# A change to a kernel

A Trainium2 kernel in Tile for eight cores. Each change is traced through the code before it is run; then its result is given, and at the end why.

## The inputs

From the reference program:

~~~python
D_MODEL = 1024
BATCH = 1
SEQ = 1024
DEPTH = 1
D_MIX = D_MODEL
HEAD_DIM = 128
GM_HEADS = 4
GM_WIDTH = GM_HEADS * HEAD_DIM
GM_CHUNK = 128
DN_HEADS = 4
DN_DK = 128
DN_DV = 128
DN_KEY = DN_HEADS * DN_DK
DN_VAL = DN_HEADS * DN_DV
DN_CHUNK = 64
CONV_W = 4
D_IN = 2 * GM_WIDTH + 2 * DN_KEY + 2 * DN_VAL + 2 * DN_HEADS
N_EXPERTS = 32
TOP_K = 4
D_FF = D_MODEL
SWIGLU_LIMIT = 7.0
SWIGLU_ALPHA = 1.702
MOE_BLOCK = 128
EPS = 1e-6
kernel_name = "hymba_gmlp_gdn_moe_layer"
_drawn_inputs = setup_float32
def setup_float32(seed: int = 0) -> dict:
    key = jax.random.key(0)
    ks = jax.random.split(key, 20)
    f32 = jnp.float32
    nrm = lambda k, shape, scale: jax.random.normal(k, shape, f32) * scale
    gain = lambda k, shape: 1.0 + 0.02 * jax.random.normal(k, shape, f32)
    dt = jnp.exp(jax.random.uniform(ks[8], (DEPTH, DN_HEADS), f32, np.log(1e-3), np.log(1e-1)))
    return {
        "x": nrm(ks[0], (BATCH, SEQ, D_MODEL), 1.0),
        "norm_mix_g": gain(ks[1], (DEPTH, D_MODEL)),
        "w_in": nrm(ks[2], (DEPTH, D_MODEL, D_IN), D_MODEL ** -0.5),
        "gm_norm_g": gain(ks[3], (DEPTH, GM_HEADS, HEAD_DIM)),
        "gm_ws": nrm(ks[4], (DEPTH, GM_HEADS, GM_CHUNK, GM_CHUNK), GM_CHUNK ** -0.5),
        "gm_bs": gain(ks[5], (DEPTH, GM_HEADS, GM_CHUNK)),
        "dn_conv_w": nrm(ks[6], (DEPTH, CONV_W, 3 * DN_KEY), CONV_W ** -0.5),
        "dn_a_log": jnp.log(jax.random.uniform(ks[7], (DEPTH, DN_HEADS), f32, 1.0, 16.0)),
        "dn_dt_bias": dt + jnp.log(-jnp.expm1(-dt)),
        "dn_norm_g": gain(ks[9], (DEPTH, DN_DV)),
        "w_out": nrm(ks[10], (DEPTH, D_MIX, D_MODEL), D_MIX ** -0.5),
        "norm_ffn_g": gain(ks[11], (DEPTH, D_MODEL)),
        "router_w": nrm(ks[12], (DEPTH, D_MODEL, N_EXPERTS), D_MODEL ** -0.5),
        "router_b": nrm(ks[13], (DEPTH, N_EXPERTS), 0.01),
        "exp_w_gu": nrm(ks[14], (DEPTH, N_EXPERTS, D_MODEL, 2 * D_FF), D_MODEL ** -0.5),
        "exp_b_gu": nrm(ks[15], (DEPTH, N_EXPERTS, 2 * D_FF), 0.01),
        "exp_w_down": nrm(ks[16], (DEPTH, N_EXPERTS, D_FF, D_MODEL), D_FF ** -0.5),
        "exp_b_down": nrm(ks[17], (DEPTH, N_EXPERTS, D_MODEL), 0.01),
        "final_norm_g": gain(ks[18], (D_MODEL,)),
    }
def setup_float32(seed=0):
    import zlib
    import numpy as np
    out = dict(_drawn_inputs(seed))
    spreads = {}
    factors = {'gm_norm_g': 2.924, 'exp_b_gu': 8.0, 'exp_b_down': 8.0, 'final_norm_g': 2.9}
    for name, (base, spread) in spreads.items():
        noise = np.random.default_rng([zlib.crc32(name.encode()), seed]).standard_normal(out[name].shape)
        drawn = base * np.exp(spread * noise) if base else spread * noise
        out[name] = __import__('jax').numpy.asarray(drawn.astype(out[name].dtype))
    for name, factor in factors.items():
        out[name] = (out[name] * factor).astype(out[name].dtype)
    return out
def setup_inputs():
    return {k: jnp.asarray(v).astype(jnp.bfloat16) for k, v in setup_float32(0).items()}
~~~

## The kernel

This version passes the check below. Parts that the changes do not touch are left out, as marked.

~~~python
import concourse.bass as bass
from concourse import mybir
from concourse.libnrt import PhysicalAddress, get_dma_mask_from_physical, logical_to_physical_core_id
F32 = mybir.dt.float32
BF = mybir.dt.bfloat16
U32 = mybir.dt.uint32
I32 = mybir.dt.int32
AF = mybir.ActivationFunctionType
OP = mybir.AluOpType
PSUM = bass.MemoryType.PSUM
GROUPS = [list(range(8))]
EPS = 1e-6
W = 256
NJ = W // 128
NEARLY = 5
NLATER = 3
TRASH = 1024
WARM = 16
def input_shard_spec():
    ax = ("core_a", "core_b", "hbm")
    return {
        "exp_w_gu": (None, ax, None, None),
        "exp_b_gu": (None, ax, None),
        "exp_w_down": (None, ax, None, None),
    }
def kernel(tc, ins, outs):
    nc = tc.nc
    out = outs[0]
    V, A, G, T, S = nc.vector, nc.scalar, nc.gpsimd, nc.tensor, nc.sync
# ... lines 30 to 33 left out
    hn_all = nc.dram_tensor("hn_all", [1024, 1024], BF)
    partial = [nc.dram_tensor(f"partial{n}", [1024 + 256, 512], BF) for n in range(2)]
    const_cm = tc.tile_pool(name="const", bufs=1)
    const = const_cm.__enter__()
    wpool_cm = tc.tile_pool(name="wexp", bufs=5)
    wpool = wpool_cm.__enter__()
    ps_cm = tc.tile_pool(name="ps", bufs=1, space=PSUM)
    psp = ps_cm.__enter__()
    turn = [0]
    def bank(i, shape, dt=F32):
        return psp.tile(shape, dt, name=f"bank{i}", tag=f"bank{i}")
    def ps(shape, dt=F32):
        turn[0] = (turn[0] + 1) % 8
        return bank(turn[0], shape, dt)
    def cst(shape, dt, name):
        return const.tile(shape, dt, name=name, tag=name)
    tables = {"switch": None, "used": []}
    def nosync(first, then):
        tc.add_manual_dep(then.ins, first.ins.name,
                          mybir.DependencyInfo(mybir.DependencyClass.NoSync, mybir.DependencyReason.DATA),
                          reason="activation table")
    def sync(first, then):
        tc.add_manual_dep(then.ins, first.ins.name,
                          mybir.DependencyInfo(mybir.DependencyClass.Sync, mybir.DependencyReason.DATA), reason="order")
    def table(name):
        sw = A.preload_act_table_set(name)
        for u in tables["used"]:
            nosync(u, sw)
        if tables["switch"] is not None:
            nosync(tables["switch"], sw)
        tables["switch"], tables["used"] = sw, []
    def act_fn(*args, **kw):
        r_ = A.activation(*args, **kw)
        nosync(tables["switch"], r_)
        tables["used"].append(r_)
        return r_
    epsc = cst([128, 1], F32, "epsc")
    V.memset(epsc[:], EPS)
    def rsqrt(out_, in_, scale):
        act_fn(out_, in_, AF.Ln, bias=epsc[0:out_.shape[0], :], scale=scale)
        return act_fn(out_, out_, AF.Exp, scale=-0.5)
    mhalf = cst([128, 4], F32, "mhalf")
    G.memset(mhalf[:], -0.5)
    def power(out_, in_):
        return G.tensor_tensor(out_, in_, mhalf[:, 0:in_.shape[1]], OP.pow)
    x = ins["x"]
    w3 = ins["w_in"][0].rearrange("(k p) c -> p k c", p=128)
    S1 = tc.tile_pool(name="s1", bufs=1)
    cur = [S1.__enter__()]
    def sb(shape, dt, name, tag=None, pool=None):
        return (pool or cur[0]).tile(shape, dt, name=name, tag=tag or name)
    mixers = cur[0]
    SE = tc.tile_pool(name="se", bufs=1, side="right")
    early = SE.__enter__()
    def se(shape, dt, name, tag=None):
        return early.tile(shape, dt, name=name, tag=tag or name)
# ... lines 90 to 125 left out
    id_bf = cst([128, 128], BF, "id_bf")
# ... lines 127 to 135 left out
    id_f = cst([128, 128], F32, "id_f")
# ... lines 137 to 150 left out
    def diagonals(i):
        for j in range(4):
            G.tensor_scalar(dg[:, i, j, :], id_bf[:], cw[:, 4 * i + j:4 * i + j + 1], 0.5 if i == 1 else None, OP.mult,
                            *([OP.mult] if i == 1 else []))
    for i in (1, 2, 0):
        diagonals(i)
    DD = [sb([128, 2, 2, 128], BF, f"DD{g2}") for g2 in range(2)]
# ... lines 158 to 170 left out
    pt = [bank(i, [128, 2, 4, 128], BF) for i in range(4)]
    for c in range(4):
# ... lines 173 to 180 left out
        if c % 2:
            for k in range(8):
                to, fr = xT[:, k, c * 128 - 125:c * 128 + 131], pt[k // 2][:, k % 2, c - 1:c + 1, :].rearrange("p c t -> p (c t)")
                if k % 2:
                    A.activation(to, fr, AF.Copy, scale=gmix[:, k:k + 1])
                else:
                    V.tensor_scalar(to, fr, gmix[:, k:k + 1], None, OP.mult)
        if c == 0:
            pth = bank(6, [128, 8, 4], BF)
            for k in range(8):
                T.transpose(pth[:, k, :], xh[:, k * 128:(k + 1) * 128], id_bf[0:4, 0:4])
            hx = sb([128, 8, 4], F32, "hx")
            V.tensor_copy(hx[:], pth[:])
# ... lines 194 to 198 left out
            pth2 = bank(6, [128, 4])
            T.matmul(pth2[:], lhsT=ones_f[:], rhs=hqs[:], start=True, stop=True)
            rrh = sb([128, 4], F32, "rrh")
            rsqrt(rrh[:], pth2[:], 1.0 / 1024)
# ... lines 203 to 222 left out
    S.dma_start(fg[:], ins["norm_ffn_g"][0:1, :].to_broadcast([128, 1024]))
    bds = cst([32, 1024], BF, "bds")
    S.dma_start(bds[:], ins["exp_b_down"][0])
    bgu_r = cst([64, 128], BF, "bgu_r")
    S.dma_start(bgu_r[:], ins["exp_b_gu"][0].rearrange("e (m p) -> (e m) p", p=128))
    fing = cst([128, 512], BF, "fing")
    for n in range(2):
        S.dma_start(fing[n * 64:(n + 1) * 64, :], ins["final_norm_g"][n * 512:(n + 1) * 512].rearrange("(o d) -> o d", o=1).to_broadcast([64, 512]))
    wexp = [[None] * 3 for _ in range(4)]
    def expert_part(n):
        e, i = n // 3, n % 3
        if i < 2:
            return ins["exp_w_gu"][0, e].rearrange("(k p) c -> p k c", p=128)[:, :, i * 1024:(i + 1) * 1024]
        return ins["exp_w_down"][0, e].rearrange("(k p) c -> p k c", p=128)
    def load_rows(n, k0, k1, after=None, behind=None):
        e, i = n // 3, n % 3
        if k0 == 0:
            pool = wpool2 if NEARLY <= n < NEARLY + NLATER else wpool
            wexp[e][i] = pool.tile([128, 8, 1024], BF, name="wexp", tag="wexp")
        if after is not None:
            held = G.tensor_copy(wexp[e][i][:, k0, 0:1], after)
            if behind is not None:
                nosync(behind, held)
        load = S.dma_start(wexp[e][i][:, k0:k1, :], expert_part(n)[:, k0:k1, :])
        if streaming[0]:
            if len(queued) > 1:
                sync(queued[-2], load)
            if queued:
                nosync(queued[-1], load)
            queued.append(load)
    streaming = [False]
    queued = []
    def load_expert_part(n, after=None, behind=None):
        for k in (0, 4):
            load_rows(n, k, k + 4, after, behind)
# ... lines 258 to 316 left out
    def project(i, b0, b1):
        pp = [bank(b0, [128, 260]), bank(b1, [128, 256])]
        for h, (lo, hi) in enumerate(halves):
            for k in range(8):
                T.matmul(pp[h][:, 0:hi - lo], lhsT=wqkv[:, k, i, :], rhs=xT[:, k, lo:hi], start=(k == 0), stop=(k == 7))
            if h:
                V.tensor_copy(pre[:, i, lo:hi], pp[h][:, 0:hi - lo])
            else:
                A.activation(pre[:, i, lo:hi], pp[h][:, 0:hi - lo], AF.Copy)
    def convolve(i, pc, h):
        hs = slice(h * 256, (h + 1) * 256)
        for j in range(4):
            T.matmul(pc[:, hs], lhsT=dg[:, i, j, :], rhs=pre[:, i, h * 256 + j:h * 256 + j + 256], start=(j == 0), stop=(j == 3))
        return hs
    def squares(i, pn, h):
        hs = slice(h * 256, (h + 1) * 256)
        V.tensor_tensor(sqk[:, hs], act[:, i, hs], act[:, i, hs], OP.mult)
        for c in (2 * h, 2 * h + 1):
            T.matmul(pn[:, c:c + 1], lhsT=sqk[:, c * 128:(c + 1) * 128], rhs=ones_bf[:, 0:1], start=True, stop=True)
    project(1, 5, 6)
    pck = bank(7, [128, 512])
# ... lines 338 to 341 left out
    LT = sb([128, 4, 128], BF, "LT")
    for h in range(2):
# ... lines 344 to 346 left out
        squares(1, pn, h)
        c2 = slice(2 * h, 2 * h + 2)
        for c in (2 * h, 2 * h + 1):
            T.matmul(pG[:, c, :], lhsT=kT[:, c * 128:(c + 1) * 128], rhs=kT[:, c * 128:(c + 1) * 128], start=True, stop=True)
        V.tensor_scalar(rden[:, c2], pn[:, c2], EPS, None, OP.add)
        V.reciprocal(dd[:, c2], rden[:, c2])
# ... lines 353 to 355 left out
    def even(ap, s_, w=0):
        return ap.rearrange("p c (b w f) -> p c b w f", w=2, f=s_)[:, :, :, w, :]
    for li in range(7):
        s_ = 1 << li
        for g2 in range(2):
# ... lines 361 to 366 left out
            for c in range(2):
                T.matmul(p_t4[:, c], lhsT=LT[:, 2 * g2 + c, :], rhs=De[:, c], start=True, stop=True)
            for c in range(2):
                V.tensor_tensor(Te[:, c], p_t4[:, c], lvl[:, li, :].rearrange("p (b f) -> p b f", f=s_), OP.mult)
# ... lines 371 to 373 left out
            elif li < 6:
                for c in range(2):
                    T.matmul(pD4[0][:, c], lhsT=id_bf[:], rhs=De[:, c], start=True, stop=False)
                    T.matmul(pD4[0][:, c], lhsT=Dt[:, c, :], rhs=Te[:, c], start=False, stop=True)
                A.activation(De, pD4[0], AF.Copy)
            for c in range(2):
                T.matmul(pD4[1][:, c], lhsT=id_bf[:], rhs=Do[:, c], start=True, stop=False)
                T.matmul(pD4[1][:, c], lhsT=Tn[:, c, :], rhs=Do[:, c], start=False, stop=True)
            A.activation(Do, pD4[1], AF.Copy)
    rk = sb([128, 4], F32, "rk")
    nk = sb([128, 4], F32, "nk")
# ... lines 385 to 394 left out
    for c in range(4):
        T.transpose(pk[:, c, :], kT[:, c * 128:(c + 1) * 128], id_bf[:])
    for c in range(4):
        V.tensor_scalar(rhs[:, c, 0:128], pk[:, c, :], eg[:, c:c + 1], None, OP.mult)
# ... lines 399 to 406 left out
    for c in range(4):
        T.transpose(pv2[:, c, :], vT[:, c * 128:(c + 1) * 128], id_bf[:])
    for c in range(4):
        V.tensor_scalar(rhs[:, c, 128:256], pv2[:, c, :], nk[:, c:c + 1], None, OP.mult)
# ... lines 411 to 416 left out
    for c in range(4):
        T.matmul(pA[:, c, :], lhsT=kT[:, c * 128:(c + 1) * 128], rhs=qT[:, c * 128:(c + 1) * 128], start=True, stop=True)
        V.scalar_tensor_tensor(ak[:, c, 0:128], pA[:, c, :], rk[:, c:c + 1], decm[:, c, :], OP.mult, OP.mult)
    qd = egr
# ... lines 421 to 456 left out
        V.tensor_reduce(out=gss[:], in_=gsq.rearrange("p (h c) -> p h c", c=128), op=OP.add, axis=mybir.AxisListType.X)
# ... lines 458 to 461 left out
    def gmlp_tail(behind):
# ... lines 463 to 465 left out
        for h in range(4):
            hs = slice(h * 128, (h + 1) * 128)
            nosync(behind, V.scalar_tensor_tensor(vn[:, hs], gv_[:, hs], gss[:, h:h + 1], gmg[:, hs], OP.mult, OP.mult))
        vecs2_ps = bank(0, [128, 12], BF)
        T.transpose(vecs2_ps[:], rows2[:], id_bf[0:12, 0:12])
        nosync(behind, V.tensor_copy(vecs[:, 20:32], vecs2_ps[:]))
        pw = bank(4, [128, 4, 128], BF)
        for h in range(4):
            T.transpose(pw[:, h, :], ws[:, h, :], id_bf[:])
        nosync(behind, V.tensor_tensor(wsT, pw[:], tri[:].unsqueeze(1).to_broadcast([128, 4, 128]), OP.mult))
        G.tensor_tensor(rwf[:], rw[:], gffn[:].unsqueeze(2).to_broadcast([128, 8, 32]), OP.mult)
        pg = bank(0, [128, 4, 128])
        for h in range(4):
            T.matmul(pg[:, h, :], lhsT=wsT[:, h, :], rhs=vn[:, h * 128:(h + 1) * 128], start=True, stop=True)
        mixa = gb[:, 5, :].rearrange("p (h c) -> p h c", c=128)
        for h in range(4):
            V.scalar_tensor_tensor(mixa[:, h, :], pg[:, h, :], bs[:, h:h + 1], gu_[:, h * 128:(h + 1) * 128], OP.add, OP.mult)
        pm = bank(3, [128, 4, 128], BF)
        for h in range(4):
            T.transpose(pm[:, h, :], mixa[:, h, :], id_bf[:])
        A.activation(mixT[:, 0:4, :], pm[:], AF.Copy)
        bgu_ps = bank(7, [128, 64], BF)
        T.transpose(bgu_ps[:], bgu_r[:], id_bf[0:64, 0:64])
        nosync(behind, V.tensor_copy(bgu[:], bgu_ps[:]))
        bup = bgu[:].rearrange("p (e i m) -> p e i m", e=4, i=2)[:, :, 1, :]
        V.tensor_scalar(bup, bup, 1.0, None, OP.add)
    G.tensor_copy(id_f[:], id_bf[:])
    pair = cst([128, 128], F32, "pair")
    for n in range(2):
        G.tensor_tensor(pair[:, n * 64:(n + 1) * 64], id_f[:, 0:64], id_f[:, 64:128], OP.add)
    wu = sb([128, 4, 256], BF, "wu")
    Q = sb([128, 4, 128], BF, "Q")
    MT = sb([128, 4, 128], BF, "MT")
# ... lines 499 to 501 left out
    for c in range(4):
        pwu = bank(c, [128, 256])
        T.matmul(pwu[:], lhsT=DD[c // 2][:, 1, c % 2, :], rhs=rhs[:, c, :], start=True, stop=True)
        A.activation(wu[:, c, :], pwu[:], AF.Copy, scale=sc[:, c:c + 1])
    for c in range(4):
        pq = bank(c, [128, 256])
        T.matmul(pq[:], lhsT=wu[:, c, 0:128], rhs=ak[:, c, :], start=True, stop=True)
        V.scalar_tensor_tensor(MT[:, c, :], id_f[:], eg[:, 4 + c:5 + c], pq[:, 128:256], OP.mult, OP.subtract)
        V.tensor_tensor(Q[:, c, :], qd[:, c, :], pq[:, 0:128], OP.subtract)
        pst = bank(4, [128, 128])
        T.matmul(pst[:], lhsT=ak[:, c, 128:256], rhs=wu[:, c, 128:256], start=True, stop=(c == 0))
        if c:
            T.matmul(pst[:], lhsT=MT[:, c, :], rhs=st[:, c, :], start=False, stop=True)
        A.activation(st[:, c + 1, :], pst[:], AF.Copy)
    st_all = sb([128, 8, 128], BF, "st_all", "tg")
    with tc.collective(replica_groups=GROUPS, shared_outs=[st_all[:]], sems=1) as cc:
# ... lines 518 to 520 left out
    R = sb([128, 4, 128], BF, "R", "LT")
    po = bank(6, [128, 4, 128])
    for c in range(4):
        T.matmul(po[:, c, :], lhsT=ak[:, c, 0:128], rhs=wu[:, c, 128:256], start=(c == 0), stop=False)
        T.matmul(po[:, c, :], lhsT=Q[:, c, :], rhs=st[:, c, :], start=False, stop=False)
    for c in range(1, 4):
        if c == 1:
            G.tensor_copy(ph[:, 0, :], id_bf[:])
        pp = bank(1, [128, 128])
        T.matmul(pp[:], lhsT=MT[:, c - 1, :], rhs=ph[:, c - 1, :], start=True, stop=True)
        A.activation(ph[:, c, :], pp[:], AF.Copy)
        pr = bank(2, [128, 128])
        T.matmul(pr[:], lhsT=ph[:, c, :], rhs=Q[:, c, :], start=True, stop=True)
        V.tensor_copy(R[:, c, :], pr[:])
    load_rows(2, 0, 4, st[:, 4, 0:1], cc.last_trigger)
# ... lines 536 to 541 left out
    for c in range(4):
        carried = T.matmul(po[:, c, :], lhsT=(R if c else Q)[:, c, :], rhs=s_in[:], start=False, stop=(c == 3))
    oss = sb([128, 4], F32, "oss")
    osq = sb([128, 4, 128], F32, "osq", "egr")
    A.activation(osq[:, 2:4, :], po[:, 2:4, :], AF.Square)
    V.tensor_reduce(out=oss[:, 2:4], in_=osq[:, 2:4, :], op=OP.add, axis=mybir.AxisListType.X)
    for c in range(2):
        V.tensor_tensor(oss[:, 2:4], oss[:, 2:4], sig[:, 2:4], OP.mult)
        A.activation(osq[:, c, :], po[:, c, :], AF.Square, scale=sig[:, c:c + 1], accum_out=oss[:, c:c + 1])
    rsqrt(oss[:], oss[:], 1.0 / 128)
    V.tensor_tensor(oss[:], oss[:], sig[:], OP.mult)
# ... lines 553 to 562 left out
    wpool2_cm = tc.tile_pool(name="wexp2", bufs=NLATER, reuse_waits="tile", side="right")
    wpool2 = wpool2_cm.__enter__()
    SG = tc.tile_pool(name="sg", bufs=1, reuse_waits="tile", side="right")
    cur[0] = SG.__enter__()
    ph1 = [bank(4 + n, [128, 512]) for n in range(2)]
    for n in range(2):
        for k in range(4):
            m_ = T.matmul(ph1[n][:], lhsT=mixT[:, k, :], rhs=wout[:, k, n * 512:(n + 1) * 512], start=(k == 0), stop=False)
            nosync(carried, m_)
    for part in ((2, 6, 8), (3, 0, 4), (3, 4, 8), (4, 0, 4), (4, 4, 8), (5, 0, 2)):
        load_rows(*part, snd[:, 0, 0, 0:1], cc.last_trigger)
    mixb = sb([128, 4, 128], BF, "mixb", "MT", mixers)
    V.tensor_copy(mixb[:].unsqueeze(2), rcv[:].rearrange("p (h a) f -> p h a f", a=2)[:, :, bass.ds(half, 1), :])
    pm2 = ps([128, 4, 128], BF)
    for h in range(4):
        T.transpose(pm2[:, h, :], mixb[:, h, :], id_bf[:])
    V.tensor_copy(mixT[:, 4:8, :], pm2[:])
    h1 = cst([128, 1024], F32, "h1")
    hs2 = cst([128, 2], F32, "hs2")
    hss = cst([128, 1], F32, "hss")
    hsq = sb([128, 1024], BF, "hsq", "dec", mixers)
    hT = sb([128, 8, 128], F32, "hT")
    for n in range(2):
        for k in range(4, 8):
            T.matmul(ph1[n][:], lhsT=mixT[:, k, :], rhs=wout[:, k, n * 512:(n + 1) * 512], start=False, stop=(k == 7))
    for n in range(2):
        ns = slice(n * 512, (n + 1) * 512)
        V.tensor_tensor(h1[:, ns], ph1[n][:], xo[:, ns], OP.add)
        A.activation(hsq[:, ns], h1[:, ns], AF.Square, accum_out=hs2[:, n:n + 1])
        pht = ps([128, 4, 128])
        for k in range(4):
            T.transpose(pht[:, k, :], h1[:, (4 * n + k) * 128:(4 * n + k + 1) * 128], id_f[:])
        A.activation(hT[:, 4 * n:4 * n + 4, :], pht[:], AF.Copy)
    V.tensor_tensor(hss[:], hs2[:, 0:1], hs2[:, 1:2], OP.add)
    rsqrt(hss[:], hss[:], 1.0 / 1024)
    hn = sb([128, 1024], BF, "hn", "decm", mixers)
    V.scalar_tensor_tensor(hn[:], h1[:], hss[:], fg[:], OP.mult, OP.mult)
    plg = ps([128, 32])
    for k in range(8):
        T.matmul(plg[:], lhsT=hT[:, k, :], rhs=rwf[:, k, :], start=(k == 0), stop=(k == 7))
# ... lines 603 to 605 left out
    V.max(out=m8[:], in_=lg[:])
# ... lines 607 to 610 left out
    V.match_replace(out=rest[:], in_to_replace=m8[:], in_values=lg[:], imm_value=-3.0e38)
# ... lines 612 to 616 left out
    den = sb([128, 1], F32, "den")
    V.scalar_tensor_tensor(exm[:], ex[:], 1.0, msk[:], OP.mult, OP.mult, accum_out=den[:])
    g_all = cst([128, 8, 32], F32, "g_all")
    with tc.collective(replica_groups=GROUPS, shared_outs=[hn_all[:, :], g_all[:]], sems=2) as cc:
        r1, r2 = cc.sems
        i2 = cc.remote_dma_broadcast_einops(g_all[:], exm[:], remote_sem=r2, repeat="R p f -> S p R f")
        i1 = sum(cc.remote_dma_broadcast_einops(hn_all[th * 512:(th + 1) * 512, :], hn[th * 64:(th + 1) * 64, :], remote_sem=r1,
                                                repeat="R p f -> S (R p) f") for th in range(2))
        cc.wait_inc(r2, i2, acquire=[g_all[:]])
        cc.wait_inc(r1, i1, acquire=[hn_all[:, :]])
# ... lines 627 to 630 left out
    V.tensor_scalar(gate[:], exm[:], den[:], None, OP.mult)
    pgt = ps([32, 128])
    T.transpose(pgt[:], gate[:], id_f[:])
    gT = cst([32, 128], BF, "gT")
    A.activation(gT[:], pgt[:], AF.Copy)
    SG.__exit__(None, None, None)
    S1.__exit__(None, None, None)
    turn[0] = 7
    M0 = tc.tile_pool(name="route", bufs=1, reuse_waits="tile")
    mcur = [M0.__enter__()]
    def mb(shape, dt, name):
        return mcur[0].tile(shape, dt, name=name, tag=name)
# ... lines 643 to 646 left out
    iow = mb([128, 128], F32, "iow")
    G.iota(iow[:], pattern=[[1, 128]], base=0, channel_multiplier=0, allow_small_or_imprecise_dtypes=True)
    iow_b = mb([128, 128], BF, "iow_b")
    G.tensor_copy(iow_b[:], iow[:])
    pio = mb([128, 1], F32, "pio")
    G.iota(pio[:], pattern=[[0, 1]], base=0, channel_multiplier=1, allow_small_or_imprecise_dtypes=True)
    pio_t = mb([128, NJ], F32, "pio_t")
    for j in range(NJ):
        G.tensor_scalar(pio_t[:, j:j + 1], pio[:], float(TRASH + 128 * j), None, OP.add)
    c3 = mb([128, 8, 4], BF, "c3")
    for th in range(2):
        hp = slice(th * 64, th * 64 + 64)
        G.iota(c3[hp, :, 0], pattern=[[0, 8]], base=0, channel_multiplier=1, allow_small_or_imprecise_dtypes=True)
        G.iota(c3[hp, :, 1], pattern=[[1, 8]], base=8 * th, channel_multiplier=0, allow_small_or_imprecise_dtypes=True)
    G.memset(c3[:, :, 2:4], 1.0)
    ustr = mb([128, 128], BF, "ustr")
# ... lines 663 to 666 left out
    V.tensor_reduce(out=dinv[:], in_=g_all[:], op=OP.add, axis=mybir.AxisListType.X)
    V.reciprocal(dinv[:], dinv[:])
    ppos = ps([128, 8, 4])
    T.matmul(ppos[:], lhsT=ustr[:], rhs=mk[:], start=True, stop=False)
    for t in range(7):
        T.matmul(ppos[:, t + 1:8, :], lhsT=ones_bf[:], rhs=mk[:, t:t + 1, :].to_broadcast([128, 7 - t, 4]),
                 start=False, stop=(t == 6))
    pcnt = ps([128, 4])
    for t in range(8):
        T.matmul(pcnt[:], lhsT=ones_bf[:], rhs=mk[:, t, :], start=(t == 0), stop=(t == 7))
    nj1 = mb([128, 8, 4], F32, "nj1")
    pos = mb([128, 8, 4], F32, "pos")
    V.tensor_scalar(nj1[:], ppos[:], 128.0, None, OP.is_ge)
    V.scalar_tensor_tensor(pos[:], nj1[:], -128.0, ppos[:], OP.mult, OP.add)
    RR = mb([128, 8, 4, NJ, 4], BF, "RR")
    rsel = mb([128, 8, 4, NJ], F32, "rsel")
    V.tensor_tensor(rsel[:, :, :, 1], nj1[:], mk[:], OP.mult)
    V.tensor_tensor(rsel[:, :, :, 0], mk[:], rsel[:, :, :, 1], OP.subtract)
    G.tensor_tensor(glg[:], glx[:], dinv[:].unsqueeze(2).to_broadcast([128, 8, 4]), OP.mult)
    for j in range(NJ):
        G.tensor_tensor(RR[:, :, :, j, 0:3], rsel[:, :, :, j:j + 1].to_broadcast([128, 8, 4, 3]),
                        c3[:, :, 0:3].unsqueeze(2).to_broadcast([128, 8, 4, 3]), OP.mult)
        G.tensor_tensor(RR[:, :, :, j, 3], rsel[:, :, :, j], glg[:], OP.mult)
    cnt = mb([128, 4], F32, "cnt")
    V.tensor_copy(cnt[:], pcnt[:])
    posr = mb([128, 8, 4], F32, "posr")
    V.tensor_copy(posr[:], ppos[:])
    M1 = tc.tile_pool(name="moe", bufs=1, reuse_waits="tile")
    mp = M1.__enter__()
    mcur[0] = mp
    M2 = tc.tile_pool(name="moe2", bufs=2, reuse_waits="tile")
    mp2 = M2.__enter__()
    zero = mb([128, 512], BF, "zero")
    P = mb([128, 8, 4, 128], BF, "P")
    sl = mb([128, 4, NJ, 4], F32, "sl")
    idf = mb([128, 4, NJ, 2], F32, "idf")
    idx = mb([128, 4, NJ, 2], I32, "idx")
    hg = mb([128, 4, NJ], F32, "hg")
    tr = mb([128, 4, NJ], F32, "tr")
    routed = []
    def route(e):
        psl = ps([128, NJ, 4])
        for t in range(8):
            V.tensor_scalar(P[:, t, e, :], iow_b[:], pos[:, t, e:e + 1], None, OP.is_equal)
            m_ = T.matmul(psl[:], lhsT=P[:, t, e, :], rhs=RR[:, t, e], start=(t == 0), stop=(t == 7))
        routed.append(m_)
        V.tensor_copy(sl[:, e], psl[:])
        V.scalar_tensor_tensor(idf[:, e, :, 0], sl[:, e, :, 1], 64.0, sl[:, e, :, 0], OP.mult, OP.add)
        V.tensor_scalar(tr[:, e], sl[:, e, :, 2], -1.0, 1.0, OP.mult, OP.add)
        V.tensor_tensor(tr[:, e], tr[:, e], pio_t[:], OP.mult)
        V.tensor_tensor(idf[:, e, :, 1], tr[:, e], idf[:, e, :, 0], OP.add)
        V.tensor_copy(idx[:, e], idf[:, e])
        return V.tensor_scalar(hg[:, e], sl[:, e, :, 3], 1.0 / 1.702, None, OP.mult)
    sh = lambda eng, ap, i: ap.shape_from_register(eng.shape_register(i))
    gb_ = [mb([128, W], BF, f"g_{i}") for i in range(3)]
    ub_ = [mb([128, W], BF, f"u_{i}") for i in range(3)]
    sb_ = [mb([128, W], BF, f"s_{i}") for i in range(3)]
    yT = mb([128, 8, W], BF, "yT")
    for i in range(3):
        for t_ in (gb_[i], ub_[i], sb_[i]):
            G.memset(t_[:], 0.0)
    G.memset(yT[:], 0.0)
    table("silu_and_others")
    Xg, XT, HT = {}, {}, {}
    def gather(e):
        for j in range(NJ):
            Xg[e, j] = mp2.tile([128, 1024], BF, name="Xg", tag="Xg", bufs=4)
            g_ = G.indirect_dma_start(out=Xg[e, j][:], out_offset=None, in_=hn_all[:, :],
                                      in_offset=bass.IndirectOffsetOnAxis(ap=idx[:, e, j, 0:1].bitcast(U32), axis=0))
        return g_
    def turn_in(e):
        XT[e] = mp2.tile([128, 8, W], BF, name="XT", tag="XT")
        for j in range(NJ):
            px = ps([128, 8, 128], BF)
            for k in range(8):
                T.transpose(px[:, k, :], Xg[e, j][:, k * 128:(k + 1) * 128], id_bf[:])
            cp = V.tensor_copy(XT[e][:, 0:4, j * 128:(j + 1) * 128], px[:, 0:4, :])
            if vlast[0] is not None:
                nosync(vlast[0], cp)
            A.activation(XT[e][:, 4:8, j * 128:(j + 1) * 128], px[:, 4:8, :], AF.Copy)
    def gate_up(e, m):
        if m == 0:
            for eng in (T, A, V):
                val = eng.value_load(cni[0:1, e:e + 1], min_val=1, max_val=W)
                eng.move_shape([eng.shape_register(e)], [[(1, val)]])
            HT[e] = mp2.tile([128, 8, W], BF, name="HT", tag="HT")
        pgu = [ps([128, W]) for _ in range(2)]
        for i in range(2):
            for k in range(8):
                T.matmul(sh(T, pgu[i][:], e), lhsT=wexp[e][i][:, k, m * 128:(m + 1) * 128], rhs=sh(T, XT[e][:, k, :], e),
                         start=(k == 0), stop=(k == 7))
        g_, u_, s_ = gb_[m % 3], ub_[m % 3], sb_[m % 3]
        g1 = V.tensor_scalar(sh(V, g_[:], e), sh(V, pgu[0][:], e), bgu[:, e * 16 + m:e * 16 + m + 1], 7.0, OP.add, OP.min)
        if vlast[0] is not None:
            nosync(vlast[0], g1)
        vlast[0] = g1
        u1 = A.activation(sh(A, u_[:], e), sh(A, pgu[1][:], e), AF.Identity, bias=bgu[:, e * 16 + 8 + m:e * 16 + 9 + m])
        s1 = act_fn(sh(A, s_[:], e), sh(A, g_[:], e), AF.Silu, scale=1.702)
        if alast[0] is not None:
            nosync(alast[0], u1)
        nosync(u1, s1)
        alast[0] = s1
        if m:
            product(e, m - 1)
    vlast, alast = [None], [None]
    def product(e, m):
        u_ = ub_[m % 3]
        nosync(vlast[0], V.tensor_scalar(sh(V, u_[:], e), sh(V, u_[:], e), 8.0, -6.0, OP.min, OP.max))
        vlast[0] = V.tensor_tensor(HT[e][:, m, :], u_[:], sb_[m % 3][:], OP.mult)
    def down(e, ms):
        py = {m: ps([128, W]) for m in ms}
        for k in list(range(6)) + [6, 7]:
            for m in ms:
                T.matmul(sh(T, py[m][:], e), lhsT=wexp[e][2][:, k, m * 128:(m + 1) * 128], rhs=sh(T, HT[e][:, k, :], e),
                         start=(k == 0), stop=(k == 7))
        for m in ms:
            A.activation(sh(A, yT[:, m, :], e), sh(A, py[m][:], e), AF.Copy)
    turned = [None]
    def keep_clock(n, after):
        pwarm = ps([128, 4, 128])
        for i in range(n):
            w_ = T.matmul(pwarm[:], lhsT=ones_bf[:], rhs=ones_bf[:].unsqueeze(1).to_broadcast([128, 4, 128]), start=True, stop=True)
            if after is not None:
                nosync(after, w_)
        return w_
    def turn_out(e, n):
        for j in range(NJ):
            pt = ps([128, 4, 128], BF)
            for k in range(4):
                turned[0] = T.transpose(pt[:, k, :], yT[:, 4 * n + k, j * 128:(j + 1) * 128], id_bf[:])
            ysb = mp2.tile([128, 512], BF, name="ysb", tag="ysb", bufs=4)
            if j:
                A.activation(ysb[:], pt[:].rearrange("p k f -> p (k f)"), AF.Copy, scale=hg[:, e, j:j + 1])
            else:
                V.tensor_scalar(ysb[:], pt[:].rearrange("p k f -> p (k f)"), hg[:, e, j:j + 1], None, OP.mult)
            sc_ = G.indirect_dma_start(out=partial[n][:, :], out_offset=bass.IndirectOffsetOnAxis(ap=idx[:, e, j, 1:2].bitcast(U32), axis=0),
                                       in_=ysb[:], in_offset=None, compute_op=OP.add)
            if j == 0:
                first = sc_
            else:
                tc.declare_no_dep(sc_.ins, first.ins, reason="distinct rows")
        return sc_
    def further_rounds():
        F1 = tc.tile_pool(name="over", bufs=1)
        fp = F1.__enter__()
        F2 = tc.tile_pool(name="over2", bufs=2)
        fq = F2.__enter__()
        def fb(shape, dt, name):
            return fp.tile(shape, dt, name="o_" + name, tag=name)
        nrf = fb([128, 2, 4], F32, "nrf")
        nri = fb([128, 4], I32, "nri")
        V.tensor_scalar(nrf[:, 0, :], cnt[:], float(W), 1.0, OP.is_gt, OP.add)
        for r in range(2, 1024 // W):
            V.tensor_scalar(nrf[:, 1, :], cnt[:], float(W * r), None, OP.is_gt)
            V.tensor_tensor(nrf[:, 0, :], nrf[:, 0, :], nrf[:, 1, :], OP.add)
        V.tensor_copy(nri[:], nrf[:, 0, :])
        r4 = fb([128, 8, 4, 4], BF, "r4")
        V.tensor_tensor(r4[:, :, :, 0:3], mk[:].unsqueeze(3).to_broadcast([128, 8, 4, 3]),
                        c3[:, :, 0:3].unsqueeze(2).to_broadcast([128, 8, 4, 3]), OP.mult)
        V.tensor_tensor(r4[:, :, :, 3], mk[:], glg[:], OP.mult)
        pe = fb([128, NJ, 8], F32, "pe")
        r4e = fb([128, 8, 4], BF, "r4e")
        be = fb([128, 16], F32, "be")
        slo = fb([128, NJ, 4], F32, "slo")
        ido = fb([128, 2, NJ], F32, "ido")
        idxo = fb([128, 2, NJ], I32, "idxo")
        tro = fb([128, NJ], F32, "tro")
        hgo = fb([128, NJ], F32, "hgo")
        XTo = mp2.tile([128, 8, 256], BF, name="XT", tag="XT")
        HTo = mp2.tile([128, 8, 256], BF, name="HT", tag="HT")
        go, uo, so = gb_[0], ub_[0], sb_[0]
        with tc.For_i(0, 4) as e:
            rounds = nc.values_load(nri[0:1, bass.ds(e, 1)], min_val=1, max_val=1024 // W)
            with tc.For_i(1, rounds) as _:
# ... lines 841 to 845 left out
                for j in range(NJ):
                    pso = ps([128, 4])
                    for t in range(8):
                        V.tensor_scalar(P[:, t, 2 + j, :], iow_b[:], pe[:, j, t:t + 1], None, OP.is_equal)
                        T.matmul(pso[:], lhsT=P[:, t, 2 + j, :], rhs=r4e[:, t, :], start=(t == 0), stop=(t == 7))
                    V.tensor_copy(slo[:, j, :], pso[:])
# ... lines 852 to 857 left out
                for j in range(NJ):
                    xg = fq.tile([128, 1024], BF, name="o_xg", tag="xg")
                    G.indirect_dma_start(out=xg[:], out_offset=None, in_=hn_all[:, :],
                                         in_offset=bass.IndirectOffsetOnAxis(ap=idxo[:, 0, j:j + 1].bitcast(U32), axis=0))
                    px = ps([128, 8, 128], BF)
                    for k in range(8):
                        T.transpose(px[:, k, :], xg[:, k * 128:(k + 1) * 128], id_bf[:])
                    V.tensor_copy(XTo[:, :, j * 128:(j + 1) * 128], px[:])
                with tc.For_i(0, 8) as m:
                    pgu = ps([128, 2, W])
                    for i in range(2):
                        wt = fq.tile([128, 8, 1, 128], BF, name="o_wt", tag="wt")
# ... lines 870 to 876 left out
                with tc.For_i(0, 8) as m:
                    wt = fq.tile([128, 8, 1, 128], BF, name="o_wt", tag="wt")
                    S.dma_start(wt[:], ins["exp_w_down"][0].rearrange("e (k p) c -> p k e c", p=128)[:, :, bass.ds(e, 1), bass.ds(m * 128, 128)])
                    py = ps([128, W])
                    for k in range(8):
                        T.matmul(py[:], lhsT=wt[:, k, 0, :], rhs=HTo[:, k, 0:W], start=(k == 0), stop=(k == 7))
                    A.activation(yT[:, bass.ds(m, 1), 0:W].rearrange("p a f -> p (a f)"), py[:], AF.Copy)
                for n in range(2):
                    for j in range(NJ):
                        pt = ps([128, 4, 128], BF)
                        for k in range(4):
                            T.transpose(pt[:, k, :], yT[:, 4 * n + k, j * 128:(j + 1) * 128], id_bf[:])
                        yo = fq.tile([128, 512], BF, name="o_y", tag="y")
                        V.tensor_scalar(yo[:], pt[:].rearrange("p k f -> p (k f)"), hgo[:, j:j + 1], None, OP.mult)
                        G.indirect_dma_start(out=partial[n][:, :], out_offset=bass.IndirectOffsetOnAxis(ap=idxo[:, 1, j:j + 1].bitcast(U32), axis=0),
                                             in_=yo[:], in_offset=None, compute_op=OP.add)
        F2.__exit__(None, None, None)
        F1.__exit__(None, None, None)
    route(0)
    gather(0)
    last = route(1)
    fetched = gather(1)
    keep_clock(7, routed[-1])
    zeroed = G.memset(zero[:], 0.0)
    sync(last, zeroed)
    nosync(fetched, zeroed)
    for n in range(2):
        S.dma_start(partial[n][0:1024, :].rearrange("(c p) f -> p c f", p=128),
                    zero[:].unsqueeze(1).to_broadcast([128, 8, 512]))
    over = mb([128, 1], F32, "over")
    overi = mb([128, 1], I32, "overi")
    V.tensor_reduce(out=over[:], in_=cnt[:], op=OP.max, axis=mybir.AxisListType.X)
    nosync(last, V.tensor_copy(overi[:], over[:]))
    most = nc.values_load(overi[0:1, 0:1], min_val=0, max_val=1024)
    with tc.If(most > W):
        further_rounds()
    cni = mb([128, 4], I32, "cni")
    V.tensor_scalar(cnt[:], cnt[:], float(W), 1.0, OP.min, OP.max)
    V.tensor_copy(cni[:], cnt[:])
    streaming[0] = True
    load_rows(5, 6, 8, hg[:, 1, 0:1], fetched)
    for n in (6, 7):
        load_expert_part(n)
    turn_in(0)
    for e in range(4):
        for m in range(8):
            gate_up(e, m)
            if m in (1, 3) and e:
                turn_out(e - 1, m // 2)
            if m == 7:
                product(e, 7)
            if e == 0 and m in (1, 3):
                route(2 + m // 2)
        for n in {0: (8, 9), 1: (10, 11)}.get(e, ()):
            load_expert_part(n)
        if e < 3:
            turn_in(e + 1)
        if e < 2:
            gather(e + 2)
        if e == 3:
            pieces = wpool.tile([128, 2, 8, 512], BF, name="pieces", tag="wexp")
            done = tc.collective(replica_groups=GROUPS, shared_outs=[pieces[:]], sems=2)
            cc = done.__enter__()
        for m in range(8):
            if m in (0, 4, 5, 6, 7):
                down(e, range(m, max(m, 3) + 1))
            if e == 3 and m in (5, 7):
                first = turn_out(e, m // 7)
    late = mb([128, 64], BF, "late")
    tail = G.memset(late[:], 0.0)
    nosync(first, tail)
    for th in range(2):
        inc = 0
        for n in range(2):
            inc += cc.remote_dma_broadcast_einops(pieces[n * 64:(n + 1) * 64, th], partial[n][th * 512:(th + 1) * 512, :], remote_sem=cc.sems[th],
                                                  rearrange="R (S p) f -> S p R f")
            if th == 0 and n == 0:
                sync(tail, cc.last_trigger)
        cc.wait_inc(cc.sems[th], inc, acquire=[pieces[:, th]])
    done.__exit__(None, None, None)
    f_all = wpool.tile([128, 8, 2, 512], BF, name="wexp", tag="wexp")
    V.memset(f_all[:], 0.0)
    fin = wpool.tile([128, 2, 512], F32, name="fin", tag="wexp")
    fsq = mb([128, 512], BF, "fsq")
    fs2 = mb([128, 2], F32, "fs2")
    fss = mb([128, 2], F32, "fss")
    fo = mb([128, 2, 512], BF, "fo")
    table("natural_log_exp_and_others")
    pf = [ps([128, 512]) for _ in range(2)]
    pss = ps([128, 2])
    for th in range(2):
        tok = slice(th * 64, (th + 1) * 64)
        for n in range(2):
            np_, ns = slice(n * 64, (n + 1) * 64), slice(n * 512, (n + 1) * 512)
            nosync(turned[0], T.matmul(pf[th][np_, :], lhsT=id_f[:, tok], rhs=h1[:, ns], start=True, stop=False))
            T.matmul(pf[th][np_, :], lhsT=gT[:, tok], rhs=bds[:, ns], start=False, stop=False)
    keep_clock(8, None)
    for th in range(2):
        for r in range(8):
            T.matmul(pf[th][:], lhsT=id_bf[:], rhs=pieces[:, th, r, :], start=False, stop=(r == 7))
        A.activation(fsq[:], pf[th][:], AF.Square, accum_out=fs2[:, th:th + 1])
        V.tensor_tensor(fin[:, th, :], pf[th][:], fing[:], OP.mult)
        T.matmul(pss[:, th:th + 1], lhsT=pair[:], rhs=fs2[:, th:th + 1], start=True, stop=True)
        rsqrt(fss[:, th:th + 1], pss[:, th:th + 1], 1.0 / 1024)
        V.tensor_scalar(fo[:, th, 0:320], fin[:, th, 0:320], fss[:, th:th + 1], None, OP.mult)
        A.activation(fo[:, th, 320:512], fin[:, th, 320:512], AF.Copy, scale=fss[:, th:th + 1])
    with tc.collective(replica_groups=GROUPS, shared_outs=[f_all[:]], sems=2) as cc:
        for arm in tc.SwitchCoreId([mybir.EngineType.Pool]):
            rank = arm.logical % 8
            phys = [logical_to_physical_core_id(arm.logical - rank + r, arm.node_id_4, trn_type="TRN2") for r in range(8)]
            to = PhysicalAddress.from_phys(phys[0], node_id=arm.node_id_4)
            mask = get_dma_mask_from_physical(arm.pa.phys, phys[0])
            for th in range(2):
                cc.remote_dma(f_all[:, rank, th], fo[:, th], remote_sem=cc.sems[th], pid=to.pnc, routing_id=to.rid, dma_engine_mask=mask)
            if rank == 0:
                inc = sum(bin(get_dma_mask_from_physical(p, phys[0])).count("1") for p in phys)
                for th in range(2):
                    cc.wait_inc(cc.sems[th], inc, acquire=[f_all[:, :, th]])
    for th in range(2):
        for n in range(2):
            for a in range(2):
                (A if a else S).dma_start(
                    out[0, a * 512:(a + 1) * 512, n * 512:(n + 1) * 512].rearrange("(h u p) f -> u p h f", u=2, p=64)[th],
                    f_all[n * 64:(n + 1) * 64, :, th, :].rearrange("p (h a) f -> a p h f", a=2)[a])
    M2.__exit__(None, None, None)
    M1.__exit__(None, None, None)
    M0.__exit__(None, None, None)
    wpool2_cm.__exit__(None, None, None)
    ps_cm.__exit__(None, None, None)
    wpool_cm.__exit__(None, None, None)
    const_cm.__exit__(None, None, None)
~~~

## The check

Each version is built for the chip and then run in the instruction-level simulator with its race detector on. The run must end, and the outputs must be finite and agree with the reference within bounds. A version can fail by a data race, a semaphore race, a deadlock, NaN or inf, wrong values, a read of memory that it has not written, or a refusal by the build. The simulator fills memory that was never written with NaN and refuses most reads of bytes that still belong to an earlier tile. Tile gives a tile its slot at its first write; tiles of one tag take their slots in the order in which the code first writes them, while other ready work may be reordered; a deadlock over slots is found when the kernel is built.

## Change 1, to the kernel above

~~~diff
--- before.py
+++ after.py
@@ -707,7 +707,9 @@
     def route(e):
         psl = ps([128, NJ, 4])
         for t in range(8):
-            V.tensor_scalar(P[:, t, e, :], iow_b[:], pos[:, t, e:e + 1], None, OP.is_equal)
+            sel = V.tensor_scalar(P[:, t, e, :], iow_b[:], pos[:, t, e:e + 1], None, OP.is_equal)
+            if e > 1:
+                nosync(turned_in[0], sel)
             m_ = T.matmul(psl[:], lhsT=P[:, t, e, :], rhs=RR[:, t, e], start=(t == 0), stop=(t == 7))
         routed.append(m_)
         V.tensor_copy(sl[:, e], psl[:])
@@ -734,16 +736,18 @@
             g_ = G.indirect_dma_start(out=Xg[e, j][:], out_offset=None, in_=hn_all[:, :],
                                       in_offset=bass.IndirectOffsetOnAxis(ap=idx[:, e, j, 0:1].bitcast(U32), axis=0))
         return g_
+    turned_in = [None]
     def turn_in(e):
         XT[e] = mp2.tile([128, 8, W], BF, name="XT", tag="XT")
         for j in range(NJ):
-            px = ps([128, 8, 128], BF)
+            px = [ps([128, 4, 128], BF) for _ in range(2)]
             for k in range(8):
-                T.transpose(px[:, k, :], Xg[e, j][:, k * 128:(k + 1) * 128], id_bf[:])
-            cp = V.tensor_copy(XT[e][:, 0:4, j * 128:(j + 1) * 128], px[:, 0:4, :])
+                T.transpose(px[k // 4][:, k % 4, :], Xg[e, j][:, k * 128:(k + 1) * 128], id_bf[:])
+            cp = V.tensor_copy(XT[e][:, 0:4, j * 128:(j + 1) * 128], px[0][:])
             if vlast[0] is not None:
                 nosync(vlast[0], cp)
-            A.activation(XT[e][:, 4:8, j * 128:(j + 1) * 128], px[:, 4:8, :], AF.Copy)
+            A.activation(XT[e][:, 4:8, j * 128:(j + 1) * 128], px[1][:], AF.Copy)
+        turned_in[0] = cp
     def gate_up(e, m):
         if m == 0:
             for eng in (T, A, V):
@@ -925,8 +929,8 @@
                 turn_out(e - 1, m // 2)
             if m == 7:
                 product(e, 7)
-            if e == 0 and m in (1, 3):
-                route(2 + m // 2)
+            if e == 0 and m in (2, 4):
+                route(1 + m // 2)
         for n in {0: (8, 9), 1: (10, 11)}.get(e, ()):
             load_expert_part(n)
         if e < 3:
@@ -955,28 +959,32 @@
         cc.wait_inc(cc.sems[th], inc, acquire=[pieces[:, th]])
     done.__exit__(None, None, None)
     f_all = wpool.tile([128, 8, 2, 512], BF, name="wexp", tag="wexp")
-    V.memset(f_all[:], 0.0)
     fin = wpool.tile([128, 2, 512], F32, name="fin", tag="wexp")
     fsq = mb([128, 512], BF, "fsq")
-    fs2 = mb([128, 2], F32, "fs2")
+    fs2 = mb([128, 2, 2], F32, "fs2")
     fss = mb([128, 2], F32, "fss")
     fo = mb([128, 2, 512], BF, "fo")
     table("natural_log_exp_and_others")
-    pf = [ps([128, 512]) for _ in range(2)]
+    pf = [[ps([128, 256]) for _ in range(2)] for _ in range(2)]
     pss = ps([128, 2])
     for th in range(2):
         tok = slice(th * 64, (th + 1) * 64)
         for n in range(2):
-            np_, ns = slice(n * 64, (n + 1) * 64), slice(n * 512, (n + 1) * 512)
-            nosync(turned[0], T.matmul(pf[th][np_, :], lhsT=id_f[:, tok], rhs=h1[:, ns], start=True, stop=False))
-            T.matmul(pf[th][np_, :], lhsT=gT[:, tok], rhs=bds[:, ns], start=False, stop=False)
+            np_ = slice(n * 64, (n + 1) * 64)
+            for c in range(2):
+                cs = slice(n * 512 + c * 256, n * 512 + c * 256 + 256)
+                nosync(turned[0], T.matmul(pf[th][c][np_, :], lhsT=id_f[:, tok], rhs=h1[:, cs], start=True, stop=False))
+                T.matmul(pf[th][c][np_, :], lhsT=gT[:, tok], rhs=bds[:, cs], start=False, stop=False)
     keep_clock(8, None)
     for th in range(2):
-        for r in range(8):
-            T.matmul(pf[th][:], lhsT=id_bf[:], rhs=pieces[:, th, r, :], start=False, stop=(r == 7))
-        A.activation(fsq[:], pf[th][:], AF.Square, accum_out=fs2[:, th:th + 1])
-        V.tensor_tensor(fin[:, th, :], pf[th][:], fing[:], OP.mult)
-        T.matmul(pss[:, th:th + 1], lhsT=pair[:], rhs=fs2[:, th:th + 1], start=True, stop=True)
+        for c in range(2):
+            cs = slice(c * 256, c * 256 + 256)
+            for r in range(8):
+                T.matmul(pf[th][c][:], lhsT=id_bf[:], rhs=pieces[:, th, r, cs], start=False, stop=(r == 7))
+            A.activation(fsq[:, cs], pf[th][c][:], AF.Square, accum_out=fs2[:, th, c:c + 1])
+            V.tensor_tensor(fin[:, th, cs], pf[th][c][:], fing[:, cs], OP.mult)
+        for c in range(2):
+            T.matmul(pss[:, th:th + 1], lhsT=pair[:], rhs=fs2[:, th, c:c + 1], start=(c == 0), stop=(c == 1))
         rsqrt(fss[:, th:th + 1], pss[:, th:th + 1], 1.0 / 1024)
         V.tensor_scalar(fo[:, th, 0:320], fin[:, th, 0:320], fss[:, th:th + 1], None, OP.mult)
         A.activation(fo[:, th, 320:512], fin[:, th, 320:512], AF.Copy, scale=fss[:, th:th + 1])
~~~

### Trace

1. The hunks, in order.
 - `route`: the mask writes into `P` get a no-sync edge from `turned_in[0]` for experts 2 and 3.
 - `turn_in`: the one `px` `[128, 8, 128]` BF becomes two `[128, 4, 128]` BF tiles, so two PSUM turns per `j`. `turned_in[0]` is set to the last `cp`.
 - Expert loop: `route(2)` and `route(3)` move from m = 1, 3 to m = 2, 4.
 - Tail: `V.memset(f_all[:], 0.0)` is removed (pool tag `wexp`). `fs2` grows to `[128, 2, 2]`, and `pf` becomes four `[128, 256]` tiles.
 - Tail loops: bias, sum, square and product run per column half `c`, and `pss` accumulates two matmuls.

2. The new edge in `route`. Is `turned_in[0]` ever None when used? `route(0)` and `route(1)` fail `e > 1`. `turn_in(0)` runs before `for e in range(4)`, so at e = 0, m = 2 the name holds the j = 1 copy of expert 0. At m = 4 it is the same copy, since `turn_in(1)` comes after the m loop. `turned_in = [None]` executes before any call of `route`. Can the edge form a cycle? The copy needs the transposes of `Xg[0, 1]`, hence `gather(0)`, hence `idx[:, 0]` from `route(0)`. None of that needs `route(2)`. Both ends are on the Vector engine. No cycle.

3. The moved routes. `1 + m // 2` gives 2 at m = 2 and 3 at m = 4. `gather(2)` is called at the end of e = 0 and `gather(3)` at the end of e = 1. Each reads `idx[:, e, j, 0:1]` after `V.tensor_copy(idx[:, e], idf[:, e])` in code order. `turn_out(2, ...)` runs at e = 3, after `hg[:, 2]` exists. Each index has its writer before its reader.

4. The split `px`. Each half is 4 × 128 × 2 = 1024 bytes, which fits one 2 KiB bank. k = 0 to 3 go to `px[0][:, 0..3]` and k = 4 to 7 to `px[1][:, 0..3]`. k = 5 lands in `px[1][:, 1]` and then in `XT[:, 5]`, as before. Two successive `ps` calls take different tags, so Vector and Scalar now read different banks. A bf16 transpose writes aligned even pairs here, and nothing accumulates in those tiles. Four turns per `turn_in` instead of two only shifts the rotation. Each tile's transposes precede its copies, and no held bank waits for a later tile of its own tag in these lines.

5. The four `pf` tiles. Six consecutive turns are used: four `pf`, `pss` and `pwarm`, out of eight banks. No two share a bank, and 256 × 4 = 1024 bytes fit. Does one `start=True` destroy another group's partial sum? In `pf[0][0]`, n = 0 writes partitions 0–63 and n = 1 writes 64–127. The Trainium skill says a start clears bits over the bank times the quadrants written, so the second start leaves quadrants 0 and 1 alone. The `gT` matmul for n = 0 has already added there. The later `pieces` matmul uses `start=False` over all 128 partitions and finds every used column's bits set. For c = 1, `cs` for the bias is 256:512 or 768:1024, and for `pieces` and `fing` it is 256:512. These agree, since `fing` and `pieces` hold feature half n in partition half n.

6. The sum of squares. `fs2[:, th, c:c + 1]` is written by the Scalar accumulator for c = 0 and c = 1 and read by the two `pair` matmuls after both. For `pss`, th = 0 runs start then stop. The th = 1 start clears the bank's bits, but column 0 needs no more adding and its data stays. Between th = 0 and th = 1 the only `pss` accesses are `rsqrt` reads, which the framework orders by bank. `fin[:, th, cs]` covers 0:256 and 256:512, so both reads, 0:320 and 320:512, are filled. Both operands of the `fin` product are legal, with one tensor input from PSUM. The values work out as before.

7. The removed memset. Which lines write `f_all` now? Only `cc.remote_dma(f_all[:, rank, th], fo[:, th], ..., pid=to.pnc, ...)`, where `to` is built from `phys[0]`. Every arm thus sends to core 0 of the group. Core 0 receives r = 0 to 7 and th = 0, 1, which is 8 × 2 × 512 columns over 128 partitions, the whole tile. It waits through `cc.wait_inc(cc.sems[th], inc, acquire=[f_all[:, :, th]])`. On core 0 the memset was not needed for the values.

8. What happens on core 3? Its arm has rank = 3. It sends `fo` to core 0, and the `if rank == 0` block with the wait and acquire does not exist for it. No other core targets its `f_all`. Next come the output copies, which stand after the collective and outside the arms: `(A if a else S).dma_start(out[...], f_all[n * 64:(n + 1) * 64, :, th, :]...)`. They are issued on every core, with no test on rank. Core 3 therefore reads 64 partitions × 4 ranks × 512 columns per copy, eight copies, covering the entire tile. The memset was the only local write of those bytes.

9. What lies in those bytes? `wexp` has five slots. Parts 0–4 take them first, parts 8–11 and `pieces` follow, then `fin` and `f_all` share what is freed. `f_all` is 8 × 2 × 512 × 2 = 16384 bytes per partition, the slot size of a `[128, 8, 1024]` BF weight part. So the slot carries an earlier tile's weights on cores 1 to 7, with no write for `f_all` on top.

10. Could `shared_outs=[f_all[:]]` count as the write? It names the tile as a target so that peers know it may be filled, but it moves no bytes on a core that no peer addresses. The other targets differ. `pieces`, `g_all` and `hn_all` are filled on every core by broadcasts and acquired on every core. Only `f_all` is filled on one core and read on all. The Trainium skill does not say how a declared but unfilled target is treated, so a little doubt stays. The stated check, however, refuses reads of an earlier tile's bytes.

11. Does removing the memset cause an earlier fault? With it gone, `fin` is first written before `f_all`, so the slot order of the two swaps. By then parts 8 to 11 and `pieces` are the other residents. The last needs of 8 to 10 precede `product(3, 7)` and `down(3, ...)`, and part 11 is read by `down(3, ...)`, all before the `pieces` sums. No wait on `f_all` is needed to release a slot for `fin`, so no deadlock shows. The left-out parts of `further_rounds`, `gmlp`, `gmlp_tail` and `load_rows` do not touch `f_all`.

12. Weighing. The edges, routes, PSUM split and accumulation all close. The fault is the output read of `f_all` on the seven cores to which nothing is delivered. It does not depend on the schedule. It is met at the very end, and nothing before it fails. The forecast is a refused read of bytes that still belong to an earlier tile, unless the declared collective target is counted as written.

Verdict before the run: it reads memory that it has not written, or goes out of bounds (chance of passing: 14 in 100).

### Result

The version read memory that it had not written, or went out of bounds.

~~~text
concourse.bass_interp.WorkerFailure: Worker process crashed during simulation: 2 (exit code 1), 5 (exit code 1), 6 (exit code 1), 7 (exit code 1), 8 (exit code 1)
Worker 2 raised RuntimeError: Attempt to read data for sbuf tensor wexp_3153 (id: 219) accessed memory that's potentially conflicting with
- wexp_1899 (line 241, id: 188)
(The other workers' errors are in this exception's `raised`, and on stderr.)
~~~

## Trying a fix

Step 8 found it: `wexp_3153` (id 219) fits `f_all`, named `"wexp"`; `wexp_1899` (line 241, id 188) fits an earlier weight part from `load_rows`. Only Worker 2's error is printed. Every core's output copies need a local write, so the deleted memset itself must return.

~~~diff
--- before.py
+++ after.py
@@ -960,4 +960,5 @@
     done.__exit__(None, None, None)
     f_all = wpool.tile([128, 8, 2, 512], BF, name="wexp", tag="wexp")
+    V.memset(f_all[:], 0.0)
     fin = wpool.tile([128, 2, 512], F32, name="fin", tag="wexp")
     fsq = mb([128, 512], BF, "fsq")
~~~

The memset writes all 16384 bytes per partition of `f_all` before the collective, so cores that receive nothing send out zeros, and core 0's data still lands later. `f_all` again takes its slot before `fin`, as in the passing version, with no new space. The remaining risk is a fault in the split banks or moved routes that the crash hid: `pf`, `pss` and `pwarm` use six of eight banks, and the start flags close, so it looks small. Chance of passing: 90 in 100.

The patched version passed the check.

The run confirms that the patched version passes, with the split banks and moved routes in it; no run tested those alone, and it was not run on a chip. The patch cures the fault by defining `f_all` on every core. It gives up the change's removal of `V.memset(f_all[:], 0.0)`. "must return" is too strong: output copies issued on rank 0 alone would avoid the read too. "Every core's output copies need a local write" is too wide as well: on core 0 the eight senders fill the whole tile, as step 7 counted, so the write is needed on ranks 1 to 7 alone.

## Why change 1 failed

The deciding rule is the check's refusal to read bytes that still belong to an earlier tile. The code shows that no peer fills `f_all` on ranks 1 to 7. Before the change the plain memset protected those reads.

A chip would copy stale weights into `out` on ranks 1 to 7. Whether anyone uses those outputs the code does not show; not run.

The trace in hindsight. Steps 7 and 8 decided it, and both hold. Recounted, eight copies of 64 × 4 × 512 elements are 1,048,576, which equals 128 × 8 × 2 × 512, and the slot is 16,384 bytes per partition. Step 11's last sentence is loose: `load_rows` is printed whole, no printed line of the kernel defines `gmlp`, and what the left-out lines touch cannot be read. Step 10's open doubt, that `shared_outs=[f_all[:]]` might count as the write, is settled against it by the refusal, and the patched version passes with the write back. The message names five workers, 2 and 5 to 8, not seven; it does not show what the others would have done. Step 10's contrast between targets rests partly on collectives whose lines are left out.

To carry over. When a memset of a collective's target is removed, check on each core who writes the tile before the reads there: peers that send to one rank leave the others with an earlier tile's bytes if all of them read it.
